# A change to a kernel

A Trainium2 kernel in raw Bass. Each change is traced through the code before it is run; then its result is given, and at the end why.

## The inputs

From the reference program:

~~~python
D_MODEL = 1024
BATCH = 1
SEQ = 256
DEPTH = 2
N_MIXERS = 2
N_META = 16
N_HEADS = 16
QK_NOPE_DIM = 64
QK_ROPE_DIM = 32
QK_HEAD_DIM = QK_NOPE_DIM + QK_ROPE_DIM
V_HEAD_DIM = 64
Q_LORA_RANK = 384
KV_LORA_RANK = 256
ROPE_THETA = 10000.0
Q_BLOCK = 128
POOL_WINDOWS = (2, 4, 8, 16)
N_POOL_GROUPS = len(POOL_WINDOWS)
POOL_GROUP_DIM = D_MODEL // N_POOL_GROUPS
D_FF = 2816
CONV_WIDTH = 3
NORM_EPS = 1e-6
N_MLA_LAYERS = len(range(0, DEPTH, N_MIXERS))
N_POOL_LAYERS = DEPTH - N_MLA_LAYERS
DEPTH_2 = 1
GLA_HEADS = 4
GLA_DK = 64
GLA_DV = 128
GLA_QK_DIM = GLA_HEADS * GLA_DK
GLA_V_DIM = GLA_HEADS * GLA_DV
GATE_RANK = 16
GATE_NORMALIZER = 16.0
CHUNK = 64
CONV_DIM = 512
IN_SPLITS = (GLA_QK_DIM, GLA_QK_DIM, GLA_V_DIM, GLA_V_DIM, GATE_RANK, CONV_DIM, CONV_DIM, CONV_DIM)
IN_DIM = sum(IN_SPLITS)
MIX_DIM = GLA_V_DIM + CONV_DIM
FFN_HIDDEN = int(math.ceil(8 * D_MODEL / 3 / 256) * 256)
PLE_DIM = 256
_drawn_inputs = setup_inputs
def setup_inputs(seed=0):
    out = dict(first_inputs(seed))
    for name, value in second_inputs(seed + 1).items():
        if name != "x":
            out[name + "_2"] = value
    return out
def setup_inputs(seed=0):
    import zlib
    import numpy as np
    out = dict(_drawn_inputs(seed))
    spreads = {}
    factors = {'ffn_conv_b': 4.541, 'b_gate_2': 7.221, 'gn_g_2': 7.096, 'ln2_g_2': 3.187, 'ln3_g_2': 8.0}
    for name, (base, spread) in spreads.items():
        noise = np.random.default_rng([zlib.crc32(name.encode()), seed]).standard_normal(out[name].shape)
        drawn = base * np.exp(spread * noise) if base else spread * noise
        out[name] = __import__('jax').numpy.asarray(drawn.astype(out[name].dtype))
    for name, factor in factors.items():
        out[name] = (out[name] * factor).astype(out[name].dtype)
    return out
~~~

## The kernel

This version passes the check below. Parts that the changes do not touch are left out, as marked.

~~~python
from contextlib import ExitStack
import numpy as np
import concourse.bass as bass
from concourse import mybir
F32 = mybir.dt.float32
F32R = mybir.dt.float32r
BF16 = mybir.dt.bfloat16
I32 = mybir.dt.int32
ALU = mybir.AluOpType
ACT = mybir.ActivationFunctionType
AX = mybir.AxisListType.X
BY_SQRT = ("c", "post0", "fpost0", "post1", "fpost1", "out")
LOOPED = ("e", "fpost0", "fpost1")
P = 128
D = 1024
DC = D // P
META, SEQ = 16, 256
T1 = META + SEQ
# ... lines 19 to 21 left out
NH, NOPE, ROPE, VD = 16, 64, 32, 64
QR, KVR = 384, 256
QC, KC = QR // P, KVR // P
TQ = 96
QT = [(0, 96), (96, 96), (192, 80)]
TT = [(0, P), (P, P), (2 * P, T1 - 2 * P)]
# ... lines 28 to 38 left out
SLOT = 24 * P
UV_BANKS = (6, 7, 4, 5, 6, 7)
WO_BANKS = ((0, 2), (1, 3), (4, 5), (0, 2))
NORM_BANK, R_BANK = 6, 7
GUESS, GUESS_A, GUESS_B = 0x5F1FFFF9, 0.703952253, 2.38924456
FACTOR = -GUESS_A * 3.0 / 8.0
PIECES = DC // 2
OVER_D, OVER_Q, OVER_KV, OVER_HEAD = range(4)
MEAN_OF = (D, QR, KVR, GDV)
PCOLS = {}
def _place(names):
    at = 0
# ... lines 51 to 74 left out
FIRST_UNIT, FIRST_BLOCK, UNITS, BLOCKS = {}, {}, [], []
for _name, _units, _tiles, _blocks, _eng in STREAM:
    FIRST_UNIT[_name], FIRST_BLOCK[_name] = len(UNITS), len(BLOCKS)
    for _u in range(_units):
        _n = len(UNITS)
        for _b in range(_blocks):
            _bank = UV_BANKS[_b] if _name == "uv" else WO_BANKS[_u][_b] if _name == "wo" else (3 * (_n % 2) + _b) % 6
            BLOCKS.append(dict(unit=_n, eng=_eng, bank=_bank,
                               freed=1 + sum(1 for x in BLOCKS if x["eng"] == _eng)))
        UNITS.append(dict(name=_name, u=_u, tiles=_tiles, first=len(BLOCKS) - _blocks, blocks=_blocks))
BY_NAME = {s[0]: s for s in STREAM}
# ... lines 86 to 92 stand in the diff
        first -= 1
    return n - first + 1
def vector_cols(n):
    if not pool_share(n):
        return UNITS[n]["tiles"] * P
    return UNITS[n]["tiles"] * P // 3 if UNITS[n]["name"] == "uqn" else (3 * UNITS[n]["tiles"] // 4) * P
class Steps:
    def __init__(self, engine, sem, marks):
        self.engine, self.sem, self.marks = engine, sem, marks
# ... lines 102 to 109 left out
    def step(self, name=None):
        self.n += 1
        if name is not None:
            self.marks[name] = (self.engine, self.n, self.label if self.i is not None else None)
        return self.sem, 1
    def now(self):
        return self.sem, self.n if self.i is None else self.i * self.stride + self.n
def program(nc, dram, marks, final):
    ctx = ExitStack()
    with ctx:
        def sb(name, shape, dt=F32, stack=None):
            return (stack or ctx).enter_context(nc.sbuf_tensor(name, shape, dt))
        def sem(name):
            return ctx.enter_context(nc.semaphore(name))
        step_sems = {e: sem(f"{e}_steps") for e in ("vector", "scalar", "pool", "tensor")}
        def done(name, i=None):
            engine, n, loop = marks.get(name, ("scalar", 1, None))
            stride = marks.get(("stride", engine, loop), 1)
            if final and name not in marks:
                raise KeyError(name)
            if isinstance(i, tuple):
                i, n = i[0], n - i[1] * stride
            return step_sems[engine], n if i is None else i * stride + n
        products = sem("products")
        high_parts, low_parts_v, low_parts_g = sem("high_parts"), sem("low_parts_v"), sem("low_parts_g")
        freed = {"v": sem("freed_v"), "a": sem("freed_a")}
        loaded = [sem("weights_loaded_0"), sem("weights_loaded_1")]
        tables_in = sem("tables_in")
        h_in = [sem(f"h_in_{c}") for c in range(PIECES)]
# ... lines 139 to 144 stand in the diff
        wl = [sb(f"w_low{s}", [P, SLOT], F32R) for s in range(2)]
        par = sb("par", [P, NPAR])
        ident = sb("ident", [P, P])
        ones = sb("ones", [P, P])
        h = sb("h", [P, DC, T1])
        m = sb("m", [P, DC, T1])
        uh = sb("u_high", [P, DC, T1], F32R)
        ul = sb("u_low", [P, DC, T1], F32R)
        acc = sb("acc", [P, 2, 3 * P])
        sq = sb("sq", [P, 2, 3 * P])
        rows = sb("r_rows", [P, T1])
        nt = sb("norm_t", [P, 8])
        eps_w = sb("eps_weights", [P, P])
        over = sb("mean_weights", [P, len(MEAN_OF)])
        row_ident = sb("row_ident", [P, P])
        ny = sb("norm_y", [P, 8])
# ... lines 161 to 167 left out
        Q = sb("q_heads", [96, NH, T1], stack=mla)
        K = sb("k_heads", [96, NH, T1], stack=mla)
        V = sb("v_tokens", [96, 3, D], stack=mla)
# ... lines 171 to 174 left out
        rope = sb("rope", [P, 2, T1], stack=att)
        ropeR = sb("rope_r", [P, 2, T1], stack=att)
        ra = sb("rope_a", [P, T1], stack=att)
        rb = sb("rope_b", [P, T1], stack=att)
        kr = sb("k_rope", [P, T1], stack=att)
# ... lines 180 to 200 left out
        kl = sb("gla_k_level", [P, 512])
        gv = sb("gla_v", [P, 2, 512])
        Sd = sb("gla_s_diag", [P, 2, 4 * P])
        S01 = sb("gla_s_far", [P, 2, 2 * P])
        lmask = sb("level_masks", [P, 8, P], I32)
# ... lines 206 to 211 stand in the diff
        def through(n):
            return UNITS[n]["first"] + UNITS[n]["blocks"]
        def first_pieces():
            w = UNITS[0]["tiles"] * P // PIECES
            return [slice(p * w, (p + 1) * w) for p in range(PIECES)]
        @block.sync
        def _(sp):
            sp.dma_start(par[:, 0:DC], dram["par"][:, 0:DC]).then_inc(gains_in, 16)
            for p, cols in enumerate(first_pieces()):
                sp.dma_start(h[:, 2 * p:2 * p + 2, :], dram["h0"][:, 2 * p:2 * p + 2, :]).then_inc(h_in[p], 16)
                sp.dma_start(raw[0][:, cols], dram["w_dq"][0, :, cols])\
                    .then_inc(loaded[0] if p == PIECES - 1 else pieces_in[p], 16)
            def slot_free(n, shared=True):
                sp.wait_ge(high_parts, n - 1)
# ... lines 226 to 231 stand in the diff
                    for u in range(units):
                        n = n0 + u
                        if n == 0:
                            continue
# ... lines 236 to 241 stand in the diff
                                sp.dma_start(dst, src_).then_inc(tables_in, 16)
                else:
                    apart = 2 if units == DC else 4 if not pool_share(n0 + 2) else 0
                    for u in range(apart):
                        slot_free(n0 + u, pool_share(n0 + u - 2))
                        sp.dma_start(raw[(n0 + u) % 2][:, 0:cols], src[u, :, :]).then_inc(loaded[(n0 + u) % 2], 16)
                    with sp.Fori(0, (units - apart) // 2) as i:
                        for k in range(apart, apart + 2):
                            n = 2 * i + (n0 + k)
                            slot_free(n, pool_share(n0 + k - 2))
                            sp.dma_start(raw[(n0 + k) % 2][:, 0:cols], src[2 * i + k, :, :])\
                                .then_inc(loaded[(n0 + k) % 2], 16)
                if name == "down0":
                    sp.wait_ge(*done("att out 7 low"))
                    sp.dma_start(wm[:, :, :], dram["window_means"]).then_inc(tables_in, 16)
                if name == "down1":
                    sp.wait_ge(products, through(FIRST_UNIT["pool"]))
                    sp.dma_start(lmask[:, :, :], dram["lmask"]).then_inc(tables_in, 16)
                    sp.dma_start(wgu[:, :], dram["wgu"]).then_inc(tables_in, 16)
                if name == "wout":
                    sp.wait_ge(*done("conv y low 3"))
                    sp.dma_start(cv[:, :, 0:SEQ], dram["p_t"]).then_inc(p_in, 16)
            for c in range(0, DC, 2):
                sp.wait_ge(*done(f"final {c + 1}"))
                sp.dma_start(dram["out"][:, c:c + 2, :], m[:, c:c + 2, 0:SEQ]).then_inc(out_written, 16)
            sp.wait_ge(out_written, 16 * DC // 2)
# ... lines 268 to 282 left out
        def _(pe):
            S = Steps("tensor", step_sems["tensor"], marks)
            def parts_ready(n, i=None):
                at = n + 1 if i is None else 2 * i + (n + 1)
                pe.wait_ge(high_parts, at)
                pe.wait_ge(low_parts_v, at)
                if pool_share(n):
                    pe.wait_ge(low_parts_g, at)
            def bank_free(b, i=None, stride=0):
                before = BLOCKS[b]["before"]
                if before is not None:
                    x = BLOCKS[before]
                    pe.wait_ge(freed[x["eng"]], x["freed"] if i is None else i * stride + x["freed"])
            def three(out, hi, lo, rhi, rlo, start, stop):
                nc.tensor.matmul(out, hi, rhi, start=start, stop=False)
                nc.tensor.matmul(out, hi, rlo, start=False, stop=False)
# ... lines 299 to 305 stand in the diff
                    parts_ready(n, i)
                for b in range(nb):
                    bank_free(U["first"] + b, i, 2 * nb)
                for at, k in enumerate(order or range(kc)):
                    if chunk_ready is not None:
# ... lines 311 to 326 stand in the diff
                        rhi, rlo = operands(b, k)
                        last = three(bank[BLOCKS[U["first"] + b]["bank"]][:, 0:T], hi, lo, rhi, rlo,
                                     k == 0, k == kc - 1)
                    last.then_inc(products, 1)
            def norm_sums(name, after, squares, last_chunk=False, over_what=None, late=(DC - 1,)):
                n, sums = len(squares), bank[NORM_BANK]
                what = over_what or [OVER_D] * n
                pe.wait_ge(*done(*after) if isinstance(after, tuple) else done(after))
                nc.tensor.matmul(sums[:, 0:n], eps_w[:, :], ones[:, 0:n], start=True, stop=False,
                                 skip_group_check=True)
                for c, x in enumerate(squares):
                    last = nc.tensor.matmul(sums[:, c:c + 1], x, over[:, what[c]:what[c] + 1], start=False,
                                            stop=not last_chunk and c == n - 1, skip_group_check=True)
                for k in late if last_chunk else ():
                    pe.wait_ge(*done(f"{name} sq {k}"))
                    for c in range(n):
                        last = nc.tensor.matmul(sums[:, c:c + 1], sq[:, k % 2, c * P:(c + 1) * P],
# ... lines 344 to 356 stand in the diff
                def wait(c):
                    i, k = (c // 2, c % 2) if name == "e" and c < DC - 2 else (None, c)
                    pe.wait_ge(*done(f"{name} u high {k}", i))
                    pe.wait_ge(*done(f"{name} u low {k}", i))
                return wait
            def squares(a, n):
                return [acc[:, a, i * P:(i + 1) * P] for i in range(-(-n // P))]
            def ffn_up(l, T, sums_name):
                n0 = FIRST_UNIT[f"up{l}"]
                us = (uh, ul)
                unit(n0, T, us, u_ready(sums_name))
                norm_sums(sums_name, f"{sums_name} acc {DC - 2}", squares(0, T), True)
                unit(n0 + 1, T, us, None, lambda: norm_rows(sums_name, token_rows(R_BANK, T)))
# ... lines 370 to 372 left out
            def ffn_down(l, T):
# ... lines 374 to 380 left out
                with pe.Fori(0, (DC - 2) // 2) as i:
                    for k in range(2):
                        unit(n0 + 2 + k, T, (xh, xl), i=i)
            pe.wait_ge(*done("constants"))
            n = FIRST_UNIT["dq"]
            def piece_ready(k):
                p = k // 2
                if p == PIECES - 1:
                    parts_ready(0)
                else:
                    pe.wait_ge(*done(f"first high {p}"))
                    pe.wait_ge(*((low_parts_v, 1) if p == PIECES - 2 else done(f"first low {p}")))
                u_ready("a0")(k)
# ... lines 394 to 407 stand in the diff
            def token_values(i):
                n = FIRST_UNIT["uv"]
                half, (q0, nq) = i // 3, QT[i % 3]
                b = UNITS[n]["first"] + i
                bank_free(b)
                out = bank[BLOCKS[b]["bank"]][0:nq, :]
                for k in range(KC):
                    at = slice(k * D + half * 512, k * D + half * 512 + 512)
                    toks = slice(q0, q0 + nq)
                    nc.tensor.matmul(out, uh[:, QC + k, toks], wh[n % 2][:, at], start=k == 0, stop=False)
                    nc.tensor.matmul(out, uh[:, QC + k, toks], wl[n % 2][:, at], start=False, stop=False)
                    last = nc.tensor.matmul(out, ul[:, QC + k, toks], wh[n % 2][:, at],
                                            start=False, stop=k == KC - 1)
                last.then_inc(products, 1)
            def head_scores(g):
                X, Y = bank[g % 2], bank[2 + g % 2]
# ... lines 424 to 430 stand in the diff
                    nc.tensor.matmul(out, Q[:, g, q0:q0 + nq], K[:, g, 0:q0 + nq], start=True, stop=False,
                                     skip_group_check=True)
                    last = nc.tensor.matmul(last_keys, ident_b[0:nq, 0:nq], mask_b[0:nq, 0:nq], start=False, stop=True,
                                            skip_group_check=True)
                last.then_inc(*S.step(f"scores {g}"))
            def head_values(g):
# ... lines 437 to 442 left out
                for c, (k0, nk) in enumerate(QT):
                    last = nc.tensor.matmul(o[:, k0:T1], V[0:nk, c, g * VD:(g + 1) * VD],
                                            PT[0:nk, g % 2, PTOFF[c]:PTOFF[c] + T1 - k0],
                                            start=c == 0, stop=c == 2)
                last.then_inc(*S.step(f"values {g}"))
            def head_transposes(g):
# ... lines 449 to 452 left out
                at = (0, 96, 288)
                for out, t, c in ((bank[4][0:96, 0:96], 0, 0), (bank[4][0:96, 96:192], 1, 0),
                                  (bank[4][0:96, 192:272], 2, 0), (bank[5][0:96, 0:96], 1, 1),
                                  (bank[5][0:96, 96:176], 2, 1), (bank[5][0:80, 176:256], 2, 2)):
                    nq, nk = QT[t][1], QT[c][1]
# ... lines 458 to 464 stand in the diff
            token_values(0)
            head_scores(0)
            token_values(1)
            head_scores(1)
# ... lines 469 to 473 left out
            pe.wait_ge(freed["v"], BLOCKS[FIRST_BLOCK["uv"] + 5]["freed"])
            def out_chunks(chunks):
                n = FIRST_UNIT["wo"]
                for k in chunks:
                    if k == 0:
                        parts_ready(n)
                        pe.wait_ge(*done(f"exp {NH - 2}"))
                    att_ready(k)
                    for b in range(2):
                        hi, lo = weights(n, k * 2 + b)
                        last = three(bank[BLOCKS[UNITS[n]["first"] + b]["bank"]][:, 0:T1], hi, lo,
                                     uh[:, k, 0:T1], ul[:, k, 0:T1], k == 0, k == DC - 1)
                        if k == DC - 1:
                            last.then_inc(products, 1)
# ... lines 488 to 510 left out
            first = UNITS[n]["first"]
            parts_ready(n)
            for half in range(2):
                for t, (t0, nt_) in enumerate(TT):
                    b = first + half * len(TT) + t
                    bank_free(b)
                    for g in range(2 * half, 2 * half + 2):
                        out = bank[BLOCKS[b]["bank"]][0:nt_, (g % 2) * 256:(g % 2) * 256 + 256]
                        for k in range(2):
# ... lines 520 to 524 left out
                            last = nc.tensor.matmul(out, ul[:, 2 * g + k, toks], wh[n % 2][:, at],
                                                    start=False, stop=k == 1)
                    last.then_inc(products, 1)
# ... lines 528 to 530 left out
            for c in range(DC):
                half, g = c // 4, c // 2
                pe.wait_ge(freed["a"], BLOCKS[first + half * len(TT) + len(TT) - 1]["freed"])
                b = first + 2 * len(TT) + c
                bank_free(b)
                for t, (t0, nt_) in enumerate(TT):
                    last = nc.tensor.matmul(bank[BLOCKS[b]["bank"]][:, t0:T1], pz[0:nt_, t, c * P:(c + 1) * P],
                                            wm[0:nt_, g, WIN_AT[t]:WIN_AT[t] + T1 - t0],
                                            start=t == 0, stop=t == len(TT) - 1)
                last.then_inc(products, 1)
# ... lines 541 to 546 left out
            def level(l):
# ... lines 548 to 555 left out
                for half in range(2):
                    part = slice(64 * half, 64 * half + 64)
                    for pair in range(2):
                        for i in range(2):
# ... lines 560 to 563 left out
                            last = nc.tensor.matmul(bank[6 + half][:, o:o + P],
# ... lines 565 to 576 left out
            for pair in range(2):
                last = nc.tensor.matmul(bank[6][:, pair * SEQ:(pair + 1) * SEQ], wgu[:, pair * P:(pair + 1) * P],
                                        glr[0:16, :], start=True, stop=True)
            last.then_inc(*S.step("gate logits"))
            for v in range(2):
                n = FIRST_UNIT["gin_v"] + v
                parts_ready(n)
                for t in range(2):
# ... lines 585 to 587 left out
                    for k in range(DC):
# ... lines 589 to 591 left out
                        last = nc.tensor.matmul(out, ul[:, k, toks], wh[n % 2][:, at], start=False, stop=k == DC - 1)
                    last.then_inc(products, 1)
            def gla_out():
                pe.wait_ge(*done(f"level {LEVEL_ORDER[8]} kept 1"))
                pe.wait_ge(freed["a"], BLOCKS[FIRST_BLOCK["gin_v"] + 3]["freed"])
                for head in range(GH):
# ... lines 598 to 604 left out
                    last = nc.tensor.matmul(o[:, at + P:at + 2 * P], gv[:, 1, ch],
                                            Sd[:, half, (pair * 2 + 1) * P:(pair * 2 + 2) * P], start=False, stop=True)
                last.then_inc(*S.step("gla out"))
            def gla_norm_sums():
                norm_sums("gn", "gla out squares",
                          [(eq, ek)[c // 4][:, (c % 4) * P:(c % 4 + 1) * P] for c in range(8)],
                          over_what=[OVER_HEAD] * 8)
# ... lines 612 to 630 left out
            for u in range(4):
                unit(FIRST_UNIT["wout"] + u, T, (xh, xl), mix_ready if u == 0 else None,
                     order=(4, 5, 6, 0, 1, 2, 3, 7) if u == 0 else None)
# ... lines 634 to 648 left out
        def _(act):
            S = Steps("scalar", step_sems["scalar"], marks)
            def high(n, i=None, first=None, middle=None):
                cols, U = UNITS[n]["tiles"] * P, UNITS[n]
                at = 16 * (n // 2 + 1)
                act.wait_ge(loaded[n % 2], at if i is None else 16 * i + at)
                if n >= 2:
                    at = through(n - 2)
                    act.wait_ge(products, at if i is None else i * 2 * UNITS[n - 2]["blocks"] + at)
                split = first_half(n) if first else 0
                if first:
                    nc.scalar.activation(wh[n % 2][:, 0:split], raw[n % 2][:, 0:split], ACT.Copy).then_inc(*S.step(first))
                if middle:
                    middle()
                nc.scalar.activation(wh[n % 2][:, split:cols], raw[n % 2][:, split:cols], ACT.Copy).then_inc(high_parts, 1)
# ... lines 664 to 687 left out
            def post(name, c, n, b, gain, k=None, i=None, stride=0, scale=None):
                T = SEQ if name == "fpost1" else T1
                src = bank[BLOCKS[b]["bank"]][:, 0:T]
                if scale is not None:
# ... lines 692 to 694 left out
                    nc.scalar.activation(sq[:, c % 2, 0:T1], src, ACT.Square, scale=scale)\
                        .then_inc(*S.step(f"{name} sq {c}"))
# ... lines 697 to 699 left out
                nc.scalar.activation(m[:, c, 0:T], src, ACT.Copy,
                                     scale=gain if scale is not None else pcol(gain, c)).then_inc(freed["a"], 1)
            def ffn_up(l, T, conv, skip=0):
                n0, b0 = FIRST_UNIT[f"up{l}"], FIRST_BLOCK[f"up{l}"]
                def x_high(turn_, j):
                    k, i = turn_
                    act.wait_ge(*done(f"x full {l} {k}", i))
                    nc.scalar.activation(xh[:, j, 0:T], xf[:, 0:T], ACT.Copy).then_inc(*S.step(f"x high {l} {k}"))
                def turn(j, place, before):
                    k, i = place
                    n = n0 + (j if i is None else 2 + int(k[1]))
                    U = UNITS[n]
# ... lines 712 to 714 left out
                    if conv:
                        if before is not None:
                            act.wait_ge(*done(f"x full {l} {k}", i))
                        for hf in range(2):
                            B = BLOCKS[U["first"] + hf]
                            act.wait_ge(freed["v"], B["freed"] if i is None else 4 * i + B["freed"])
# ... lines 721 to 730 left out
                def silu(n, i, k):
                    B = BLOCKS[UNITS[n]["first"]]
                    act.wait_ge(freed["v"], B["freed"] if i is None else 4 * i + B["freed"])
# ... lines 734 to 753 left out
            nc.scalar.activation(warm[:, :], ones[:, 0:1], ACT.Copy).then_inc(*S.step())
            act.wait_ge(gains_in, 16)
            for p, cols in enumerate(first_pieces()):
                if p < PIECES - 1:
                    act.wait_ge(pieces_in[p], 16)
                    signal = S.step(f"first high {p}")
                else:
                    act.wait_ge(loaded[0], 16)
                    signal = high_parts, 1
                nc.scalar.activation(wh[0][:, cols], raw[0][:, cols], ACT.Copy).then_inc(*signal)
# ... lines 764 to 766 left out
            high(1)
            act.wait_ge(tables_in, 64)
            n = FIRST_UNIT["dq"]
            high(n + 2)
            load_table(ACT.Sqrt)
# ... lines 772 to 782 stand in the diff
                nc.scalar.activation(uh[:, j, :], m[:, j, :], ACT.Copy, scale=g).then_inc(*S.step(f"c u high {j}"))
# ... lines 784 to 792 stand in the diff
                    src = bank[BLOCKS[FIRST_BLOCK[name] + b]["bank"]]
                    nc.scalar.activation(dst[0:64, 2 * b, :], src[0:64, 0:T1], ACT.Copy).then_inc(*S.step())
                    nc.scalar.activation(dst[0:64, 2 * b + 1, :], src[64:128, 0:T1], ACT.Copy)\
                        .then_inc(freed["a"], 1)
            heads_out("uqn", Q)
            high(FIRST_UNIT["uqn"] + 2)
            high(FIRST_UNIT["uqn"] + 3)
            heads_out("uk", K)
            high(FIRST_UNIT["wo"])
            for s in range(NH + 4):
                if s == NH:
                    high(FIRST_UNIT["wo"] + 1)
# ... lines 805 to 841 left out
            for half in range(2):
                for t, (t0, nt_) in enumerate(TT):
                    b = FIRST_BLOCK["pool"] + half * len(TT) + t
                    block_done(b)
                    nc.scalar.activation(pz[0:nt_, t, half * 512:(half + 1) * 512], bank[BLOCKS[b]["bank"]][0:nt_, :],
                                         ACT.Copy, scale=nr[0:nt_, t:t + 1]).then_inc(freed["a"], 1)
# ... lines 848 to 867 left out
            act.wait_ge(*S.now())
# ... lines 869 to 967 left out
        def _(dve):
            S = Steps("vector", step_sems["vector"], marks)
            def low(n, i=None, first=None, middle=None):
                cols, split = vector_cols(n), 0
                if first:
                    split = first_half(n)
                    dve.wait_ge(*done(first, i))
                    nc.vector.tensor_tensor(wl[n % 2][:, 0:split], raw[n % 2][:, 0:split],
                                            wh[n % 2][:, 0:split].bitcast(F32), ALU.subtract).then_inc(*S.step())
                if middle:
                    middle()
                dve.wait_ge(high_parts, n + 1 if i is None else 2 * i + (n + 1))
                nc.vector.tensor_tensor(wl[n % 2][:, split:cols], raw[n % 2][:, split:cols],
                                        wh[n % 2][:, split:cols].bitcast(F32), ALU.subtract).then_inc(low_parts_v, 1)
# ... lines 982 to 1024 left out
            def scaled(out, b, sem_and_1, T, i=None, stride=0):
                block_done(b, i, stride)
                nc.vector.tensor_tensor(out, bank[BLOCKS[b]["bank"]][:, 0:T], rows[:, 0:T], ALU.mult)\
                    .then_inc(*sem_and_1)
# ... lines 1029 to 1052 left out
            def ffn_up(l, T, conv, name, skip=0):
# ... lines 1054 to 1057 left out
                def x_full(place, of):
                    k, i = place
                    dve.wait_ge(*done(f"silu {l} {of[0]}", of[1]))
                    dve.wait_ge(*S.now())
                    value = cv[:, 1, 0:T] if conv else ur[:, 1, 2:2 + T]
                    nc.vector.tensor_tensor(xf[:, 0:T], cv[:, 0, 0:T], value, ALU.mult)\
                        .then_inc(*S.step(f"x full {l} {k}"))
# ... lines 1065 to 1069 left out
                def turn(j, place, before):
# ... lines 1071 to 1073 left out
                    dve.wait_ge(*S.now())
                    scaled(ur[:, 0, 2:2 + T_in], b, (freed["v"], 1), T_in, i, 4)
                    scaled(ur[:, 1, 2:2 + T_in], b + 1, (freed["v"], 1), T_in, i, 4)
                    if conv:
# ... lines 1078 to 1081 left out
                        for tap in (1, 0):
                            for hf in range(2):
                                if tap == 1:
                                    dve.wait_ge(*done(f"tap 2 {l} {hf} {k}", i))
                                elif hf == 0:
                                    dve.wait_ge(*S.now())
                                nc.vector.scalar_tensor_tensor(
                                    cv[:, hf, 0:T], ur[:, hf, skip + tap:skip + tap + T], pcol(f"cw{l}", (tap * 2 + hf) * FC + j),
                                    cv[:, hf, 0:T], ALU.mult, ALU.add).then_inc(*S.step(f"taps {l} {hf} {k}"))
                        if before is not None:
                            x_low(place, j - 1)
                    else:
                        def full():
# ... lines 1095 to 1111 left out
            nc.vector.memset(ones[:, :], 1.0).then_inc(*S.step())
            nc.vector.memset(eps_w[:, :], EPS / P).then_inc(*S.step())
            for i, n in enumerate(MEAN_OF):
                nc.vector.memset(over[:, i:i + 1], 1.0 / n).then_inc(*S.step())
# ... lines 1116 to 1118 left out
            nc.vector.memset(sq[:, :, :], 0.0).then_inc(*S.step())
            nc.vector.memset(acc[:, :, :], 0.0).then_inc(*S.step("constants"))
            for p, cols in enumerate(first_pieces()):
                if p < PIECES - 1:
                    dve.wait_ge(*done(f"first high {p}"))
                    signal = (low_parts_v, 1) if p == PIECES - 2 else S.step(f"first low {p}")
                    nc.vector.tensor_tensor(wl[0][:, cols], raw[0][:, cols], wh[0][:, cols].bitcast(F32),
                                            ALU.subtract).then_inc(*signal)
                for c in range(2 * p, 2 * p + 2):
                    u_low("a0", c, T1, 0, "mix_pre0")
            low(1)
            dve.wait_ge(tables_in, 64)
            nc.vector.tensor_scalar(row_ident[:, :], ident[:, :], FACTOR, None, ALU.mult).then_inc(*S.step())
# ... lines 1132 to 1147 stand in the diff
                if j >= 1:
                    c = j - 1
                    dve.wait_ge(*done(f"c u high {c}"))
# ... lines 1151 to 1156 stand in the diff
                block_done(b + hf)
                nc.vector.tensor_tensor(dst[:, :], bank[BLOCKS[b + hf]["bank"]][:, 0:T1], ropeR[:, hf, :], ALU.mult)\
                    .then_inc(freed["v"], 1)
# ... lines 1160 to 1167 stand in the diff
                    if hf == 0:
                        dve.wait_ge(*S.now())
# ... lines 1170 to 1180 stand in the diff
                b, nq = FIRST_BLOCK["uv"] + i, QT[t][1]
                block_done(b)
                nc.vector.tensor_copy(V[0:nq, t, half * 512:(half + 1) * 512], bank[BLOCKS[b]["bank"]][0:nq, :])\
                    .then_inc(freed["v"], 1)
            for s in range(NH + 4):
                for i in ((0,), (1,), (2, 3))[s] if s < 3 else ():
                    keep_values(i)
                if s == NH + 1:
                    low(FIRST_UNIT["wo"] + 1)
                if s < NH:
# ... lines 1191 to 1194 left out
                    dve.wait_ge(*S.now())
# ... lines 1196 to 1216 left out
                if s >= 5 and s % 2 == 1:
                    pair = (s - 5) // 2
                    dve.wait_ge(*done(f"att out {pair} high"))
                    nc.vector.tensor_tensor(ul[:, pair, :], bank[6 + pair % 2][:, 0:T1], uh[:, pair, :].bitcast(F32),
                                            ALU.subtract).then_inc(*S.step(f"att out {pair} low"))
# ... lines 1222 to 1237 left out
            for pair in range(2):
                block_done(b + 1 + pair)
                nc.vector.scalar_tensor_tensor(gq[:, pair * T:(pair + 1) * T], bank[BLOCKS[b + 1 + pair]["bank"]][:, 0:T],
                                               float(GDK) ** -0.5, rows[:, 0:T], ALU.mult, ALU.mult)\
                    .then_inc(freed["v"], 1)
# ... lines 1243 to 1247 left out
            for pair in range(2):
                nc.vector.tensor_scalar(pre[:, pair * T:(pair + 1) * T], bank[6][:, pair * T:(pair + 1) * T],
                                        pcol("b_gate", pair), None, ALU.add).then_inc(*S.step())
            dve.wait_ge(*S.now())
# ... lines 1252 to 1366 left out
                nc.vector.tensor_tensor(h[:, c, META:T1], h[:, c, META:T1], bank[BLOCKS[b]["bank"]][:, 0:T], ALU.add)\
                    .then_inc(freed["v"], 1)
            for u in range(4):
# ... lines 1370 to 1374 left out
                if u == 1:
                    for k in range(2):
                        dve.wait_ge(*done(f"p high {k}"))
                        nc.vector.tensor_tensor(xl[:, 8 + k, 0:T], cv[:, k, 0:T], xh[:, 8 + k, 0:T].bitcast(F32),
                                                ALU.subtract).then_inc(*S.step(f"p low {k}"))
# ... lines 1380 to 1396 left out
            for u in range(4):
# ... lines 1398 to 1402 left out
                for b in range(2):
# ... lines 1404 to 1406 left out
                    dve.wait_ge(*S.now())
                    nc.vector.tensor_tensor(h[:, c, META:T1], h[:, c, META:T1], cv[:, b, 0:T], ALU.add)\
                        .then_inc(*S.step(f"out h {c}"))
                dve.wait_ge(*S.now())
            norm("out", tiles_of(T))
            dve.wait_ge(*done("out rows"))
# ... lines 1413 to 1416 left out
        def _(pool):
            S = Steps("pool", step_sems["pool"], marks)
            def low(n, i=None):
                if not pool_share(n):
                    return
                at = slice(vector_cols(n), UNITS[n]["tiles"] * P)
                pool.wait_ge(high_parts, n + 1 if i is None else 2 * i + (n + 1))
                nc.gpsimd.tensor_tensor(wl[n % 2][:, at], raw[n % 2][:, at], wh[n % 2][:, at].bitcast(F32),
                                        ALU.subtract).then_inc(low_parts_g, pool_counts(n))
            def clear(after, T=T1):
                pool.wait_ge(*done(f"{after} sums"))
                nc.gpsimd.memset(acc[:, 0, 0:T], 0.0).then_inc(*S.step())
            def add_square(name, c, T, ready, a=0, k=None):
                label = c if k is None else k
                pool.wait_ge(*ready)
                pool.wait_ge(*S.now())
                step = S.step(f"{name} acc {label}")
                nc.gpsimd.tensor_tensor(acc[:, a, 0:T], acc[:, a, 0:T], sq[:, label % 2, 0:T], ALU.add).then_inc(*step)
# ... lines 1435 to 1442 left out
            def down(l, T):
                n0, b0, name = FIRST_UNIT[f"down{l}"], FIRST_BLOCK[f"down{l}"], f"fpost{l}"
                with pool.Fori(0, (DC - 2) // 2) as i:
                    S.enter(f"down{l}", i)
                    for k in range(2):
                        add_square(name, 2 * i + k, T, done(f"{name} sq {k}", i), k=k)
# ... lines 1449 to 1451 left out
                    low(n0 + c + 2)
            pool.wait_ge(*done("constants"))
            for c in range(DC - 1):
                add_square("a0", c, T1, done(f"a0 sq {c}"))
            low(0)
# ... lines 1457 to 1471 stand in the diff
                for t, w in enumerate((96, 192, T1)):
                    nq, at = QT[t][1], (0, 96, 288)[t]
                    step = S.step(f"probs {g}")
                    nc.gpsimd.tensor_scalar(Pp[0:nq, p, at:at + w], Pp[0:nq, p, at:at + w], rc[0:nq, p, t:t + 1],
                                            None, ALU.mult).then_inc(*step)
            low(8)
            for u in range(4):
                for c in range(2 * u, min(2 * u + 2, DC - 2)):
                    add_square("post0", c, T1, done(f"post0 sq {c}"))
                low(FIRST_UNIT["wo"] + u + 2)
            clear("post0")
# ... lines 1483 to 1530 left out
def _tiles(w, nb, order="kb"):
    kc, units = w.shape[0] // P, w.shape[1] // (nb * P)
# ... lines 1533 to 1535 left out
def _layout(x):
# ... lines 1537 to 1552 left out
    for q4 in range(4):
        for part in (np.arange(ROPE), swap):
# ... lines 1555 to 1583 left out
    par.update(q_norm=f("mla_q_norm")[0], kv_norm=f("mla_kv_norm")[0], pool_scale=f("pool_scale")[0],
               ln1=f("ln1_g_2")[0], ln2=f("ln2_g_2")[0], ln3=f("ln3_g_2")[0], lnf=f("lnf_g_2"),
               b_gate=f("b_gate_2")[0], conv2=f("conv_w_2")[0], gn=f("gn_g_2")[0])
# ... lines 1587 to 1591 left out
    a["rope"] = np.ascontiguousarray(np.stack([np.tile(cos, (8, 1)), np.tile(np.concatenate([-sin, sin]), (4, 1))], axis=1)
# ... lines 1593 to 1600 left out
        for i, (t0, n) in enumerate(TT):
# ... lines 1602 to 1622 left out
~~~

## The check

Each version is built for the chip and then run in the instruction-level simulator with its race detector on. The run must end, and the outputs must be finite and agree with the reference within bounds. A version can fail by a data race, a semaphore race, a deadlock, NaN or inf, wrong values, a read of memory that it has not written, or a refusal by the build. The simulator fills memory that was never written with NaN and refuses most reads of bytes that still belong to an earlier tile.

## Change 1, to the kernel above

~~~diff
--- before.py
+++ after.py
@@ -86,7 +86,7 @@
 for _i, _x in enumerate(BLOCKS):
     _x["before"] = next((j for j in range(_i - 1, -1, -1) if BLOCKS[j]["bank"] == _x["bank"]), None)
 def pool_share(n):
-    return n == FIRST_UNIT["up0"] or UNITS[n]["name"] not in ("up0", "up1", "gin_k")
+    return n == FIRST_UNIT["up0"] or UNITS[n]["name"] not in ("uqn", "uqr", "uk", "uv", "up0", "up1", "gin_k")
 def pool_counts(n):
     first = n
     while first > 0 and not pool_share(first - 1):
@@ -139,6 +139,8 @@
         pieces_in = [sem(f"first_unit_in_{c}") for c in range(PIECES - 1)]
         gains_in = sem("first_gains_in")
         p_in = sem("p_in")
+        k_rope_in = sem("k_rope_in")
+        q_rope_in = [sem(f"q_rope_in_{i}") for i in range(4)]
         out_written = sem("out_written")
         raw = [sb(f"raw{s}", [P, SLOT]) for s in range(2)]
         wh = [sb(f"w_high{s}", [P, SLOT], F32R) for s in range(2)]
@@ -206,6 +208,10 @@
         wgu = sb("w_gate_up", [16, 256])
         glr = sb("gate_low_rank", [P, 256])
         bank = [ctx.enter_context(nc.psum_tensor(f"bank{b}", [P, 512], F32)) for b in range(8)]
+        latent_sq = [sq[:, 0, 0:T1], sq[:, 1, 0:T1]] + [m[:, c, :] for c in (5, 6, 7)]
+        def first_blocks(t, k, n):
+            x = t[:, 0:3 * 8 * P].rearrange("p (k c) -> p k c", k=k)
+            return x[:, :, 0:n * P], x[:, :, n * P:8 * P]
         def pcol(name, j=0, n=1):
             return par[:, bass.ds(PCOLS[name] + j, n)]
         block = ctx.enter_context(nc.Block())
@@ -226,6 +232,10 @@
                 sp.wait_ge(low_parts_v, n - 1)
                 if shared:
                     sp.wait_ge(low_parts_g, n - 1)
+            def q_rope_out(q4):
+                sp.wait_ge(*done(f"q rope {q4}"))
+                for j in range(4):
+                    sp.dma_start(Q[64:96, 4 * q4 + j, :], m[32 * j:32 * j + 32, q4, :]).then_inc(q_rope_in[q4], 16)
             for name, units, tiles, _, _ in STREAM:
                 n0, cols, src = FIRST_UNIT[name], tiles * P, dram["w_" + name]
                 if units < 8:
@@ -236,6 +246,15 @@
                         if n >= 2:
                             slot_free(n, pool_share(n - 2))
                         sp.dma_start(raw[n % 2][:, 0:cols], src[u, :, :]).then_inc(loaded[n % 2], 16)
+                        if name == "uk":
+                            sp.wait_ge(*done("k rope full"))
+                            sp.dma_start(K[64:96, :, :], kr[64:96, :].unsqueeze(1).to_broadcast([32, NH, T1]))\
+                                .then_inc(k_rope_in, 16)
+                        if name == "uv":
+                            q_rope_out(0)
+                        if name == "wo" and u == 0:
+                            for q4 in range(1, 4):
+                                q_rope_out(q4)
                         if n == 1:
                             for dst, src_ in ((ident[:, :], dram["ident"]), (par[:, DC:NPAR], dram["par"][:, DC:NPAR]),
                                               (rope[:, :, :], dram["rope"]), (cmask[:, :], dram["cmask"])):
@@ -299,7 +318,7 @@
                 return nc.tensor.matmul(out, lo, rhi, start=False, stop=stop)
             def weights(n, j):
                 return wh[n % 2][:, j * P:(j + 1) * P], wl[n % 2][:, j * P:(j + 1) * P]
-            def unit(n, T, xs, chunk_ready=None, middle=None, i=None, order=None):
+            def unit(n, T, xs, chunk_ready=None, middle=None, i=None, order=None, between={}):
                 U = UNITS[n]
                 nb, kc = U["blocks"], U["tiles"] // U["blocks"]
                 if n > 0:
@@ -311,16 +330,21 @@
                         chunk_ready(k)
                     if middle is not None and at == kc // 2:
                         middle()
+                    if at in between:
+                        between[at]()
                     for b in range(nb):
                         hi, lo = weights(n, k * nb + b)
                         last = three(bank[BLOCKS[U["first"] + b]["bank"]][:, 0:T], hi, lo,
                                      xs[0][:, k, 0:T], xs[1][:, k, 0:T], at == 0, at == kc - 1)
                         if at == kc - 1:
                             last.then_inc(products, 1)
-            def blocks_in_turn(n, T, operands, kc):
+            def blocks_in_turn(n, T, operands, kc, first_low=None, first=0):
                 U = UNITS[n]
-                parts_ready(n)
+                if first_low is not None:
+                    pe.wait_ge(*done(first_low))
                 for b in range(U["blocks"]):
+                    if b == first:
+                        parts_ready(n)
                     bank_free(U["first"] + b)
                     for k in range(kc):
                         hi, lo = weights(n, k * U["blocks"] + b)
@@ -344,13 +368,13 @@
                                                 over[:, OVER_D:OVER_D + 1], start=False,
                                                 stop=k == DC - 1 and c == n - 1, skip_group_check=True)
                 last.then_inc(*S.step(f"{name} sums"))
-            def norm_rows(name, outs):
+            def norm_rows(name, outs, first=0, signal=None):
                 pe.wait_ge(*done(f"{name} inverse"))
                 for c, out in enumerate(outs):
                     unit_rows = ident if name in BY_SQRT else row_ident
-                    last = nc.tensor.matmul(out, ny[:, c:c + 1].to_broadcast([P, P]), unit_rows[:, 0:out.shape[1]],
+                    last = nc.tensor.matmul(out, ny[:, first + c:first + c + 1].to_broadcast([P, P]), unit_rows[:, 0:out.shape[1]],
                                             start=True, stop=True)
-                last.then_inc(*S.step(f"{name} rows"))
+                last.then_inc(*S.step(signal or f"{name} rows"))
             def token_rows(b, n, at=0):
                 return [bank[b][:, at + i * P:at + min((i + 1) * P, n)] for i in range(-(-n // P))]
             def u_ready(name):
@@ -394,14 +418,24 @@
             unit(n, T1, (uh, ul), piece_ready)
             norm_sums("a0", f"a0 acc {DC - 2}", squares(0, T1), True)
             unit(n + 1, T1, (uh, ul), None, lambda: norm_rows("a0", token_rows(R_BANK, T1)))
-            unit(n + 2, T1, (uh, ul), None,
-                 lambda: norm_sums("c", "kv squares", squares(0, T1) + squares(1, T1),
-                                   over_what=[OVER_Q] * 3 + [OVER_KV] * 3))
-            norm_rows("c", token_rows(R_BANK, T1) + token_rows(NORM_BANK, T1, P))
+            def latent_sums():
+                sums = bank[NORM_BANK]
+                nc.tensor.matmul(sums[:, 0:6], eps_w[:, :], ones[:, 0:6], start=True, stop=False, skip_group_check=True)
+                for j in range(QC + KC):
+                    pe.wait_ge(*done(f"latent sq {j}"))
+                    what, at = (OVER_Q, 0) if j < QC else (OVER_KV, 3)
+                    for i, (t0, nt_) in enumerate(TT):
+                        last = nc.tensor.matmul(sums[0:nt_, at + i:at + i + 1], latent_sq[j][:, t0:t0 + nt_],
+                                                over[:, what:what + 1], start=False, stop=j == QC + KC - 1,
+                                                skip_group_check=True)
+                last.then_inc(*S.step("c sums"))
+            unit(n + 2, T1, (uh, ul),
+                 between={2: latent_sums, 3: lambda: norm_rows("c", token_rows(R_BANK, T1)),
+                          5: lambda: norm_rows("c", token_rows(NORM_BANK, T1, P), 3, "c rows of kv")})
             for k in range(QC):
                 u_ready("c")(k)
-            for name in ("uqn", "uqr"):
-                blocks_in_turn(FIRST_UNIT[name], T1, lambda b, k: (uh[:, k, :], ul[:, k, :]), QC)
+            blocks_in_turn(FIRST_UNIT["uqn"], T1, lambda b, k: (uh[:, k, :], ul[:, k, :]), QC, "uqn first low", 4)
+            blocks_in_turn(FIRST_UNIT["uqr"], T1, lambda b, k: (uh[:, k, :], ul[:, k, :]), QC)
             for k in range(QC, QC + KC):
                 u_ready("c")(k)
             blocks_in_turn(FIRST_UNIT["uk"], T1, lambda b, k: (uh[:, QC + k, :], ul[:, QC + k, :]), KC)
@@ -424,7 +458,7 @@
                 if g >= 2:
                     pe.wait_ge(*done(f"exp {g - 2}"))
                 pe.wait_ge(freed["a"], BLOCKS[FIRST_BLOCK["uk"] + (5, 6, 7)[min(g, 2)]]["freed"])
-                pe.wait_ge(*done(f"q rope {g // 4}"))
+                pe.wait_ge(q_rope_in[g // 4], 64)
                 for out, last_keys, (q0, nq) in ((X[0:96, 0:96], X[0:96, 0:96], QT[0]),
                                                  (X[0:96, 96:288], X[0:96, 192:288], QT[1]),
                                                  (Y[0:80, 0:T1], Y[0:80, 192:T1], QT[2])):
@@ -458,7 +492,7 @@
                     src = Pp[0:nq, g % 3, at[t] + 96 * c:at[t] + 96 * c + nk]
                     last = nc.tensor.transpose(out, src, ident[0:nq, 0:nq])
                 last.then_inc(*S.step(f"transposes {g}"))
-            pe.wait_ge(*done("k rope"))
+            pe.wait_ge(k_rope_in, 16)
             pe.wait_ge(tables_in, 64)
             pe.wait_ge(*done("bf16 mask"))
             parts_ready(FIRST_UNIT["uv"])
@@ -772,11 +806,9 @@
             for j in range(QC + KC):
                 b = FIRST_BLOCK["dq"] + j
                 act.wait_ge(freed["v"], BLOCKS[b]["freed"])
-                if j >= 2:
-                    act.wait_ge(*done(f"latent acc {j - 2}"))
-                nc.scalar.activation(sq[:, j % 2, 0:T1], m[:, j, :], ACT.Square).then_inc(*S.step(f"latent sq {j}"))
+                nc.scalar.activation(latent_sq[j], m[:, j, :], ACT.Square).then_inc(*S.step(f"latent sq {j}"))
+            high(n + 3)
             rms("c", 6)
-            high(n + 3)
             for j in range(QC + KC):
                 act.wait_ge(*done(f"latent {j}"))
                 g = pcol("q_norm", j) if j < QC else pcol("kv_norm", j - QC)
@@ -784,9 +816,6 @@
             high(n + 4)
             nc.scalar.activation(mask_b[:, :], cmask[:, :], ACT.Copy).then_inc(*S.step())
             nc.scalar.activation(ident_b[:, :], ident[0:96, 0:96], ACT.Copy).then_inc(*S.step("bf16 mask"))
-            act.wait_ge(*done("k rope full"))
-            nc.scalar.activation(K[64:96, :, :], kr[64:96, :].unsqueeze(1).to_broadcast([32, NH, T1]), ACT.Copy)\
-                .then_inc(*S.step("k rope"))
             def heads_out(name, dst):
                 for b in range(8):
                     block_done(FIRST_BLOCK[name] + b)
@@ -1132,16 +1161,22 @@
             norm("a0", tiles_of(T1))
             low(2)
             keep_rows("a0", T1)
+            for j in range(QC + KC):
+                scaled(m[:, j, :], FIRST_BLOCK["dq"] + j, (freed["v"], 1), T1)
             nc.vector.tensor_tensor(psg[:, :], pcol("pool_scale", 0, 8), pcol("mix_post1", 0, 8), ALU.mult)\
                 .then_inc(*S.step("pool gains"))
             for hf in range(2):
                 nc.vector.tensor_tensor(ropeR[:, hf, :], rope[:, hf, :], rows[:, :], ALU.mult).then_inc(*S.step())
-            for j in range(QC + KC):
-                scaled(m[:, j, :], FIRST_BLOCK["dq"] + j, (freed["v"], 1), T1)
             norm("c", 6)
-            low(3)
+            n = FIRST_UNIT["uqn"]
+            uqn_low, uqn_raw, uqn_high = (first_blocks(t[n % 2], QC, 4) for t in (wl, raw, wh))
+            dve.wait_ge(high_parts, n + 1)
+            nc.vector.tensor_tensor(uqn_low[0], uqn_raw[0], uqn_high[0].bitcast(F32), ALU.subtract)\
+                .then_inc(*S.step("uqn first low"))
             dve.wait_ge(*done("c rows"))
             for j in range(QC + KC + 1):
+                if j == QC:
+                    dve.wait_ge(*done("c rows of kv"))
                 if j < QC + KC:
                     r = bank[R_BANK][:, 0:T1] if j < QC else bank[NORM_BANK][:, P:P + T1]
                     nc.vector.tensor_tensor(m[:, j, :], m[:, j, :], r, ALU.mult).then_inc(*S.step(f"latent {j}"))
@@ -1151,6 +1186,8 @@
                     g = pcol("q_norm", c) if c < QC else pcol("kv_norm", c - QC)
                     nc.vector.scalar_tensor_tensor(ul[:, c, :], m[:, c, :], g, uh[:, c, :].bitcast(F32),
                                                    ALU.mult, ALU.subtract).then_inc(*S.step(f"c u low {c}"))
+            nc.vector.tensor_tensor(uqn_low[1], uqn_raw[1], uqn_high[1].bitcast(F32), ALU.subtract)\
+                .then_inc(low_parts_v, 1)
             b = FIRST_BLOCK["dkr"]
             dve.wait_ge(*S.now())
             for hf, dst in ((0, kr), (1, rb)):
@@ -1160,8 +1197,9 @@
             freed_wait(b + 1)
             nc.vector.tensor_tensor(kr[:, :], kr[:, :], rb[:, :], ALU.add).then_inc(*S.step("k rope full"))
             low(4)
-            low(5)
             for q4 in range(4):
+                if q4 == 1:
+                    low(5)
                 b = FIRST_BLOCK["uqr"] + 2 * q4
                 for hf, dst in ((0, ra), (1, rb)):
                     block_done(b + hf)
@@ -1170,11 +1208,7 @@
                     nc.vector.tensor_tensor(dst[:, :], bank[BLOCKS[b + hf]["bank"]][:, 0:T1], rope[:, hf, :], ALU.mult)\
                         .then_inc(freed["v"], 1)
                 freed_wait(b + 1)
-                for j in range(4):
-                    part = slice(32 * j, 32 * j + 32)
-                    step = S.step(f"q rope {q4}")
-                    nc.vector.tensor_tensor(Q[64:96, 4 * q4 + j, :], ra[part, :], rb[part, :], ALU.add)\
-                        .then_inc(*step)
+                nc.vector.tensor_tensor(m[:, q4, :], ra[:, :], rb[:, :], ALU.add).then_inc(*S.step(f"q rope {q4}"))
             low(6)
             def keep_values(i):
                 half, t = i // 3, i % 3
@@ -1457,15 +1491,7 @@
             low(1)
             clear("a0")
             low(2)
-            for j in range(QC + KC):
-                pool.wait_ge(*done(f"latent sq {j}"))
-                pool.wait_ge(*S.now())
-                step = S.step("kv squares" if j == QC + KC - 1 else f"latent acc {j}")
-                a = 0 if j < QC else 1
-                nc.gpsimd.tensor_tensor(acc[:, a, 0:T1], acc[:, a, 0:T1], sq[:, j % 2, 0:T1], ALU.add).then_inc(*step)
-            for n in range(3, 8):
-                low(n)
-            clear("c")
+            low(FIRST_UNIT["wo"])
             for g in range(NH):
                 p = g % 3
                 pool.wait_ge(*done(f"row inverse {g}"))
~~~

### Trace

1. Hunks in order.
- `pool_share` drops uqn, uqr, uk, uv: `low_parts_g`, `slot_free`, `parts_ready`, `vector_cols`.
- New semaphores `k_rope_in`, `q_rope_in[4]`.
- New views `latent_sq` (`sq`, `m[5..7]`) and `first_blocks` (three tiles by eight blocks).
- SP issues DMAs m→Q rows 64:96 and kr→K rows 64:96 between weight loads.
- `unit` gains `between`; `blocks_in_turn` gains `first_low`, `first`; `norm_rows` gains `first`, `signal`.
- PE: `latent_sums` replaces `norm_sums("c")` inside unit 2; c rows split over banks 7 and 6.
- `head_scores` waits `q_rope_in`; the start of attention waits `k_rope_in`.
- ACT: squares go to `latent_sq`, `high(n + 3)` moves before `rms`, the K copy is removed.
- DVE: `scaled` moves earlier, uqn's low part is split, `low(5)` moves, q rope writes `m[:, q4]`.
- Pool: latent sums, `low(3..6)` and `clear("c")` are removed; `low(wo)` stays.

2. Numbering. `high(n + 3)` with n=0, `range(3, 8)` followed by `low(8)`, and `low(FIRST_UNIT["wo"] + u + 2)` fix uqn=3, uqr=4, uk=5, uv=6, wo=7..10.

3. Does `low_parts_g` still match? Pool gives 1 each for units 0, 1, 2. For 7, `pool_counts` walks back over 6, 5, 4, 3, giving 7-3+1=5 and a total of 8. `parts_ready(7)` needs 8; unit 8 adds 1. `slot_free` for loads 5..8 passes `pool_share(3..6)`=False, so no wait on Pool; load 9 waits for 8. The counts agree.

4. Does the vector engine cover the whole of uqn? `first_blocks` splits each 1024-column tile into 0:512 and 512:1024. Weight (k,b) sits at column (k*8+b)*128, so blocks 0..3 lie in the first part and 4..7 in the second. PE waits `uqn first low` before b=0 and `parts_ready(3)` at b=4, where `low_parts_v`≥4 is met only after `uqn_low[1]`. `wh[1]` is covered for the first part because DVE waited `high_parts` n+1=4. Overwriting `wl[1]` is ordered by `high(3)`, which waits products through unit 1. Load 5 into `raw[1]` waits `low_parts_v`≥4, the later DVE subtract on a FIFO engine.

5. `scaled` now follows `keep_rows` directly. Does it read `rows` too soon? The Trainium skill (VectorE) says the DRAIN does not make a same-engine read after write safe. The body of `keep_rows` is left out. In the earlier order `ropeR` read `rows` after only the `psg` multiply, with no printed wait, so any semaphore ordering had to come from `keep_rows` itself; that line cannot be seen. This stays a small residue, not a finding. `ropeR` itself is consumed after `dve.wait_ge(*S.now())` at dkr.

6. `latent_sq`. j=0,1 write `sq`; its a0 readers are Pool (finished before `a0 acc 6`) and PE's late chunk (before `a0 sums`). ACT waits `freed["v"]` from `scaled`, which follows a0 rows, hence both. j=2,3,4 write m[5], m[6], m[7], while `scaled` writes m[0..4]: no overlap. The removed `latent acc` wait protected the two-slot rotation, which no longer exists.

7. `latent_sums` writes bank 6 with no initial wait: can a0's sums still be being read? PE has already passed `norm_rows("a0")`, which waits `a0 inverse`, the product of those sums. The eps matmul starts six columns on all 128 partitions; the others accumulate with start=False into the same columns. Tile 3 writes rows 0:16 only; rows 16..127 keep eps, so the inverse is finite, and the identity multiplies them by zero. Each square is waited for by name, and m and `over` are fp32. The Trainium skill's one-bit-per-quadrant rule does no harm, since the eps matmul wrote those columns first.

8. Rows. At index 3, PE waits `c inverse`, then starts bank 7; DVE's `keep_rows` read of bank 7 precedes the inverse. At index 5 bank 6 columns 128.. are started: ACT/DVE reads of the sums finished before the inverse. `ny[:, first + c]` takes 3..5. DVE reads bank 7 after `c rows`, and bank 6 from j=3 after `c rows of kv`. While DVE reads bank 7, PE writes bank 6 and banks 0 and 1, so no bank is shared.

9. Does unit 2 deadlock? PE at index 2 needs `latent sq 4` ← `scaled` 4 ← products of unit 1 and a0 rows, all earlier on PE. DVE's `low(2)` needs `high(2)`, before the squares on ACT. ACT's `high(3)` needs products of unit 1 and load 3, which needs high_parts, v and g ≥2. Then `rms`, the inverse, index 3, DVE's latents. Index 5 needs only the same inverse. It runs through.

10. The uqn to uk chain. uqn banks are 3,4,5,0,1,2,3,4. Block 3 in bank 0 needs dkr drained; DVE does this after `uqn_low[1]`, with unit 2 finished on PE. uqr banks are 0..5,0,1; blocks 6 and 7 need q4=0 drained, which DVE does before `low(5)`. `low(5)` needs `high(5)`, after `heads_out("uqn")`, and load 5, which SP issues before its `k rope full` wait. `high(6)` needs products through uqr, reachable with q4=0 drained; load 6 precedes `q_rope_out(0)`. uk waits for q4=1..3, which DVE drains after `low(5)`. DVE's `low(6)` needs `high(6)`, before `heads_out("uk")`. Load 7 follows `q rope 0`; load 8 follows `q rope 3`. No cycle.

11. Q DMA. `m[:, q4, :]` is written after `freed_wait(b + 1)`, so both products are in. Old readers of m[0..3]: ACT's `c u high`, waited for by DVE; DVE's own ul, before `S.now()` at dkr. ra and rb are reused only after the next `S.now()` at hf=0. SP waits `q rope {q4}` and sends m[32j:32j+32] to Q[64:96, 4*q4+j], the same head order as the removed adds. Four DMAs give 64; PE waits 64, the full total, so partial increments cannot satisfy it. The Trainium skill (DMA) makes only the full increment mean the data has landed. post0's later write to m follows PE's waits for heads 12..15.

12. K DMA. The source step of zero is a broadcast, which the same page allows for a source; destination elements are named once, in 1088-byte runs. kr is complete at `k rope full`; PE waits 16. `heads_out` writes only rows 0:64. Descriptors are about 32 per engine, far from 65,535.

13. Removed Pool work: `acc[:,0]` was cleared after a0 and is not touched until post0; `acc[:,1]` stays zero from `constants`. No printed wait still names `latent acc`, `kv squares` or `k rope`. Memory growth is nil.

14. Weighing. No printed line yields a fault. The riskiest new access is the DMA read of `m` into Q, closed by `sp.wait_ge(*done(f"q rope {q4}"))` and `pe.wait_ge(q_rope_in[g // 4], 64)`. The residue is the unseen end of `keep_rows` and helper bodies. The forecast is a pass.

Verdict before the run: it passes the check (chance of passing: 85 in 100).

### Result

The version passed the check. It also gave the right result on a Trainium2 chip.

## Why change 1 passed

A near version failed with a data race:

~~~text
RaceCondition: Single-core race (core 0)
WRITE(u_high) without proper synchronization with prior op READ(u_high) which is PE instruction #176, but this WRITE is only synchronized with PE instructions through #170.
Prior Instruction I-685 :  PE Matmult out=[dt.float32@bank1_set:[[512, 128], [1, 272]]] in=[dt.float32r@u_high_set+816:[[2176, 128], [1, 272]], dt.float32r@w_low0_set+896:[[3072, 128], [1, 128]]] start_tensor_calc=False stop_tensor_calc=False tile_size=(128, 128) tile_position=(0, 0) 
[cut]
~~~

From that version to this one:

~~~diff
--- before.py
+++ after.py
@@ -369,11 +369,11 @@
                                                 stop=k == DC - 1 and c == n - 1, skip_group_check=True)
                 last.then_inc(*S.step(f"{name} sums"))
-            def norm_rows(name, outs):
+            def norm_rows(name, outs, first=0, signal=None):
                 pe.wait_ge(*done(f"{name} inverse"))
                 for c, out in enumerate(outs):
                     unit_rows = ident if name in BY_SQRT else row_ident
-                    last = nc.tensor.matmul(out, ny[:, c:c + 1].to_broadcast([P, P]), unit_rows[:, 0:out.shape[1]],
+                    last = nc.tensor.matmul(out, ny[:, first + c:first + c + 1].to_broadcast([P, P]), unit_rows[:, 0:out.shape[1]],
                                             start=True, stop=True)
-                last.then_inc(*S.step(f"{name} rows"))
+                last.then_inc(*S.step(signal or f"{name} rows"))
             def token_rows(b, n, at=0):
                 return [bank[b][:, at + i * P:at + min((i + 1) * P, n)] for i in range(-(-n // P))]
@@ -431,6 +431,6 @@
                 last.then_inc(*S.step("c sums"))
             unit(n + 2, T1, (uh, ul),
-                 between={2: latent_sums,
-                          3: lambda: norm_rows("c", token_rows(R_BANK, T1) + token_rows(NORM_BANK, T1, P))})
+                 between={2: latent_sums, 3: lambda: norm_rows("c", token_rows(R_BANK, T1)),
+                          5: lambda: norm_rows("c", token_rows(NORM_BANK, T1, P), 3, "c rows of kv")})
             for k in range(QC):
                 u_ready("c")(k)
@@ -1176,4 +1176,6 @@
             dve.wait_ge(*done("c rows"))
             for j in range(QC + KC + 1):
+                if j == QC:
+                    dve.wait_ge(*done("c rows of kv"))
                 if j < QC + KC:
                     r = bank[R_BANK][:, 0:T1] if j < QC else bank[NORM_BANK][:, P:P + T1]
~~~

Unit 2 reads `uh` and `ul` chunk by chunk, while its new early norm lets the latents overwrite those chunks. `c u high j` writes `uh[:, j, :]` after `latent j`, so for chunks 2 to 4 only the wait before that latent protects unit 2's read of chunk j.

In the near version all six rows were signalled at index 3, when PE had issued chunks 0, 1 and 2 only. The message gives offset 816 = 3*272, chunk 3; weight offset 896 = 7*128, tile 3*2+1; and bank 1, block 1 of unit 2. Six matmuls of chunk 3 separate #170 from #176, so #170 is the last row matmul. The write is likely `c u high 3`. Chunk 4 and `ul` lay equally open (not run).

Here index 3 sends only the q rows, releasing chunks 0..2. The kv rows go out at index 5, after chunks 0..4, and `if j == QC:` with `dve.wait_ge(*done("c rows of kv"))` holds latents 3 and 4 until then. The Trainium skill states that matmuls complete in program order, so that increment covers the earlier reads. In the kernel before the change, `norm_rows("c", ...)` came after the whole of unit 2. The deciding rule, that the write must be ordered after the read, is the message's.

The trace in hindsight. The forecast was right. The trace nevertheless missed the deciding risk: step 8 saw the split rows and their waits but tested PSUM banks and `ny` columns only, and step 9 tested the same stretch for deadlock. No step asked whether `c u high` or `c u low` overwrites chunks of `uh` or `ul` that unit 2 still reads. Steps 3, 10 and 11 recount correctly.

Step 5 and part of step 8 rested on the left-out bodies of `keep_rows` and `norm`; the pass settles step 5's doubt about `rows` for the simulator, and the given chip run produced the right result.

To carry over. When a norm is moved inside the matmul unit whose operands its result later overwrites, match each released chunk index against the chunks that the tensor engine has already read when the releasing signal is issued.
